# A change to a kernel

A Trainium2 kernel in raw Bass. Each change is traced through the code before it is run; then its result is given, and at the end why.

## The inputs

From the reference program:

~~~python
D_MODEL = 1024
BATCH = 1
SEQ = 256
DEPTH = 2
GRID_W = 64
CTX_LEN = 256
HEAD_DIM = 64
N_Q_HEADS = 12
N_KV_HEADS = 4
Q_PER_KV = N_Q_HEADS // N_KV_HEADS
ATTN_WIDTH = N_Q_HEADS * HEAD_DIM
KV_WIDTH = N_KV_HEADS * HEAD_DIM
N_FOURIER_GROUPS = 4
FOURIER_GROUP_DIM = 64
FOURIER_WIDTH = N_FOURIER_GROUPS * FOURIER_GROUP_DIM
MIX_WIDTH = ATTN_WIDTH + FOURIER_WIDTH
EVEN_IN_WIDTH = ATTN_WIDTH + 2 * KV_WIDTH + FOURIER_WIDTH
EVEN_SPLITS = (ATTN_WIDTH, ATTN_WIDTH + KV_WIDTH, ATTN_WIDTH + 2 * KV_WIDTH)
CONV_WIDTH = D_MODEL
CONV_K = 3
D_FF = 2816
N_EXPERTS = 8
TOP_K = 2
D_EXPERT = 3584
Q_BLOCK = 128
ROPE_THETA = 10000.0
ROPE_AXIS_DIM = HEAD_DIM // 2
NORM_EPS = 1e-6
N_EVEN = (DEPTH + 1) // 2
N_ODD = DEPTH // 2
kernel_name = 'hybrid_fourier_gqa_shortconv_moe_dit'
_drawn_inputs = setup_inputs
def setup_inputs(seed: int = 0) -> dict:
    key = jax.random.key(seed)
    ks = jax.random.split(key, 21)
    D = D_MODEL
    f32 = jnp.float32
    return {
        'x': jax.random.normal(ks[0], (BATCH, SEQ, D), f32),
        'c': jax.random.normal(ks[1], (BATCH, D), f32),
        'ctx': jax.random.normal(ks[2], (BATCH, CTX_LEN, D), f32),
        'c_ctx': jax.random.normal(ks[3], (D,), f32),
        'ada_w': _normal(ks[4], (DEPTH, D, 6 * D), D),
        'ada_b': 0.02 * jax.random.normal(ks[5], (DEPTH, 6 * D), f32),
        'norm_w': 1.0 + 0.05 * jax.random.normal(ks[6], (DEPTH, 4, D), f32),
        'e_w_in': _normal(ks[7], (N_EVEN, D, EVEN_IN_WIDTH), D),
        'e_q_gain': 1.0 + 0.05 * jax.random.normal(ks[8], (N_EVEN, HEAD_DIM), f32),
        'e_k_gain': 1.0 + 0.05 * jax.random.normal(ks[9], (N_EVEN, HEAD_DIM), f32),
        'e_w_out': _normal(ks[10], (N_EVEN, MIX_WIDTH, D), MIX_WIDTH),
        'e_ffn_gate': _normal(ks[11], (N_EVEN, D, D_FF), D),
        'e_ffn_up': _normal(ks[12], (N_EVEN, D, D_FF), D),
        'e_ffn_down': _normal(ks[13], (N_EVEN, D_FF, D), D_FF),
        'o_w_in': _normal(ks[14], (N_ODD, D, 3 * CONV_WIDTH), D),
        'o_conv_w': _normal(ks[15], (N_ODD, CONV_K, CONV_WIDTH), CONV_K),
        'o_w_out': _normal(ks[16], (N_ODD, CONV_WIDTH, D), CONV_WIDTH),
        'o_router': _normal(ks[17], (N_ODD, D, N_EXPERTS), D),
        'o_exp_gate': _normal(ks[18], (N_ODD, N_EXPERTS, D, D_EXPERT), D),
        'o_exp_up': _normal(ks[19], (N_ODD, N_EXPERTS, D, D_EXPERT), D),
        'o_exp_down': _normal(ks[20], (N_ODD, N_EXPERTS, D_EXPERT, D), D_EXPERT),
    }
def setup_inputs(seed=0):
    import zlib
    import numpy as np
    out = dict(_drawn_inputs(seed))
    spreads = {}
    factors = {'e_q_gain': 3.7, 'e_k_gain': 2.891}
    for name, (base, spread) in spreads.items():
        noise = np.random.default_rng([zlib.crc32(name.encode()), seed]).standard_normal(out[name].shape)
        drawn = base * np.exp(spread * noise) if base else spread * noise
        out[name] = jnp.asarray(drawn.astype(out[name].dtype))
    for name, factor in factors.items():
        out[name] = (out[name] * factor).astype(out[name].dtype)
    return out
~~~

## The kernel

This version passes the check below. Parts that the changes do not touch are left out, as marked.

~~~python
from contextlib import ExitStack
import numpy as np
import concourse.bass as bass
from concourse import mybir
P = 128
D = 1024
KD = D // P
SEQ = 256
TB = SEQ // P
CTX = 256
NKB = (SEQ + CTX) // P
HD = 64
# ... lines 13 to 17 left out
D_FF = 2816
NF = D_FF // P
E = 8
DE = 3584
NFE = DE // P
EPS = 1e-6
SCALE = HD ** -0.5
# ... lines 25 to 32 stand in the diff
HEAD_ORDER = [h for g in range(2) for i in range(3) for h in (6 * g + i, 6 * g + 3 + i)]
F32 = mybir.dt.float32
I32 = mybir.dt.int32
ALU = mybir.AluOpType
ACT = mybir.ActivationFunctionType
AX = mybir.AxisListType.X
ADA1_FROM = 3
def stream_order():
    order = [("mod", j) for j in range(4)] + [("win", j) for j in range(3)]
    ada0 = [("ada0", s, h) for s in range(4) for h in range(2)]
# ... lines 43 to 52 left out
    return order
ORDER = stream_order()
AT = {what: n for n, what in enumerate(ORDER)}
BASE = len(ORDER)
GU_UNITS = NFE // 2
PER_EXPERT = GU_UNITS + NFE // 4
UNITS = BASE + E * PER_EXPERT
# ... lines 60 to 66 stand in the diff
        def sb(name, shape, dt=F32):
            return ctx.enter_context(nc.sbuf_tensor(name, shape, dt))
        def sem(name):
            return ctx.enter_context(nc.semaphore(name))
        ring = sb("ring", [P, RING, UNIT])
        x = sb("x", [P, TB, D])
        hT = sb("hT", [P, KD, SEQ])
        xn = sb("xn", [P, TB, D])
        aT = sb("aT", [P, NFE * SEQ])
        hTe = sb("hTe", [P, KD, SEQ])
        acc = sb("acc", [P, 6 * D])
        gg = sb("gg", [P, 2, D])
        vec = sb("vec", [P, V_END])
        cst = sb("cst", [P, C_END])
        silu_c = sb("silu_c", [P, KD, 2])
        ab = sb("ab", [P, 5, 2, KD])
        mods0 = sb("mods0", [P, 2, KD, 2])
# ... lines 84 to 93 stand in the diff
        mod_part = xn[:, :, :].rearrange("p b (h n) -> p (b h) n", h=2)
        qT = hTe[:, 0:PAIRS, :]
        mixT = hT
        q_tok = aT[:, 0:1536].rearrange("p (b n) -> p b n", b=TB)
        k_tok = aT[:, 1536:2560].rearrange("p (b n) -> p b n", b=NKB)
        probs = aT[:, 0:2048].rearrange("p (r n) -> p r n", r=4)
        probsT = aT[:, 3584:5632].rearrange("p (r n) -> p r n", r=4)
        v_tok = aT[:, 2560:3584].rearrange("p (b n) -> p b n", b=NKB)
        f_tok = aT[:, 3584:4096].rearrange("p (b n) -> p b n", b=TB)
        dftL = aT[:, 4096:5120].rearrange("p (b n) -> p b n", b=TB)
        dftD = aT[:, 5120:5376].rearrange("p (b n) -> p b n", b=2)
        roped = aT[:, 5376:5888]
        rope_t = aT[:, 5888:6400].rearrange("p (w c b n) -> p w c b n", w=2, c=2, b=TB)
        gain_t = aT[:, 6400:6656].rearrange("p (w c n) -> p w c n", w=2, c=2)
        rotated = aT[:, 6656:7168]
        fA = [roped, rotated]
        red_rows = rotated
        gated = hTe[:, 0:4, :]
        gated_e = hT[:, 0:4, :].rearrange("p (r k) t -> p r k t", r=2)
        aT_e = aT[:, :].rearrange("p (u b n) -> p u b n", b=2, n=256)
        conv_in = hTe[:, :, :].rearrange("p k t -> p (k t)")[:, 0:2 * (SEQ + 2)].rearrange("p (r n) -> p r n", r=2)
        conv_c = hTe[:, 4:6, :]
# ... lines 116 to 121 stand in the diff
        iota, before = acc[:, 5632:5888], acc[:, 5888:6016]
        def small(a, n, w):
            return acc[:, 6016 + a:6016 + a + 2 * n].rearrange("p (b e) -> p b e", b=TB)[:, :, 0:w]
        logit, tmp8, first, second, chosen = (small(16 * i, 8, 8) for i in range(5))
        slot_of, weight_of = small(80, 9, 9), small(98, 9, 9)
        landed = [sem(f"landed{s}") for s in range(RING)]
        used = [sem(f"used{s}") for s in range(RING)]
        small_in, x_in_s, ctx_in_s, tables_in = sem("small_in"), sem("x_in"), sem("ctx_in"), sem("tables_in")
        rows_in, bias_in, late_in = sem("rows_in"), sem("bias_in"), sem("late_in")
        acc_zero, tables_ok, psum_zero, eps_ok = sem("acc_zero"), sem("tables_ok"), sem("psum_zero"), sem("eps_ok")
        silu_ok, mod_sums, mod_ok = sem("silu_ok"), sem("mod_sums"), sem("mod_ok")
        dchain, achain, pchain = sem("dve_chain"), sem("act_chain"), sem("pool_chain")
        root, xn_ok, xT_ok, x_ok = sem("root"), sem("xn_ok"), sem("xT_ok"), sem("x_ok")
        hT_act, hT_dve, raw_act, raw_dve = sem("hT_act"), sem("hT_dve"), sem("raw_act"), sem("raw_dve")
        proj, square, ssum, qk_root = sem("proj"), sem("square"), sem("ssum"), sem("qk_root")
        head_ok, v_ok = sem("head_ok"), sem("v_ok")
        kT_ps, kT_ok, fA_ps, fA_ok, qT_ps, qT_ok, f_ps, f_ok = (
            sem(n) for n in ("kT_ps", "kT_ok", "fA_ps", "fA_ok", "qT_ps", "qT_ok", "f_ps", "f_ok"))
        score, negmax, prob, probT_ps, probT_ok, pv, o_ok = (
            sem(n) for n in ("score", "negmax", "prob", "probT_ps", "probT_ok", "pv", "o_ok"))
        y_ps, kz_zero, norm_p, mod_rows, mod_part_ok = (
            sem(n) for n in ("y_ps", "kz_zero", "norm_p", "mod_rows", "mod_part_ok"))
        red_ps, red_ok, rows_ok, ada_acc = sem("red_ps"), sem("red_ok"), sem("rows_ok"), sem("ada_acc")
        gu_ps, silu_out, a_ok = sem("gu_ps"), sem("silu_out"), sem("a_ok")
        c_out, z_ok, conv_ps = sem("c_out"), sem("z_ok"), sem("conv_ps")
        logit_ps, exp_in, exp_out, chosen_ok, rank_ps, width_ok = (
            sem(n) for n in ("logit_ps", "exp_in", "exp_out", "chosen_ok", "rank_ps", "width_ok"))
        sel_ok, selw_ok, gather_ps, hTe_act, hTe_dve = (
            sem(n) for n in ("sel_ok", "selw_ok", "gather_ps", "hTe_act", "hTe_dve"))
# ... lines 151 to 156 stand in the diff
        def wait_landed(eng, what):
            n = AT[what]
            eng.wait_ge(landed[n % RING], 16 * (n // RING + 1))
        def used_up(ins, what):
            ins.then_inc(used[AT[what] % RING], 1)
        def pre_stat(norm, b):
            c = 4 * (TB * norm + b)
# ... lines 164 to 168 left out
        hstat = sb("hstat", [P, 3, 40])
        att = sb("att", [P, 3, TB * NQ])
        rt = sb("rt", [P, 8, TB])
# ... lines 172 to 178 left out
        def _(sp):
            sp.dma_start(vec[:, :], vecs).then_inc(small_in, 16)
            sp.dma_start(cst[:, :], consts).then_inc(small_in, 16)
# ... lines 182 to 185 left out
            with sp.Fori(1, UNITS // RING) as lap:
                for s in range(RING):
                    sp.wait_ge(used[s], lap)
                    sp.dma_start(ring[:, s, :], stream[lap * RING + s, :, :]).then_inc(landed[s], 16)
            for s in range(UNITS % RING):
                sp.wait_ge(used[s], UNITS // RING)
                sp.dma_start(ring[:, s, :], stream[UNITS - UNITS % RING + s, :, :]).then_inc(landed[s], 16)
        @block.gpsimd
        def _(pool):
            pool.memset(acc[:, 0:4096], 0.0).then_inc(pchain, 1)
# ... lines 196 to 198 left out
            pool.dma_start(gain_t.rearrange("p w c n -> p (w c n)"), gains.to_broadcast([P, 256])).then_inc(tables_in, 16)
            pool.wait_ge(pchain, 1)
            pool.dma_start(acc[0:1, 0:4096], ada_b[0:1, 2048:6144]).then_inc(bias_in, 16)
            for i in range(2):
                pool.dma_start(gg[:, i, :], norm_w[2 * i + 1:2 * i + 2, :].to_broadcast([P, D])).then_inc(rows_in, 16)
            pool.wait_ge(proj, 4)
            pool.memset(kz, 0.0).then_inc(kz_zero, 1)
            pool.wait_ge(red_ps, 6)
            pool.wait_ge(score, TB * NQ)
            pool.wait_ge(f_ps, 1)
# ... lines 209 to 219 stand in the diff
            def link(ins):
                links[0] += 1
                ins.then_inc(achain, 1)
                act.wait_ge(achain, links[0])
            def rms(src, junk, st, n):
                link(act.activation(junk, src, ACT.Square, accum_out=st[0]))
                act.activation(st[1], st[0], ACT.Sqrt, bias=eps[:, 0:1], scale=1.0 / n).then_inc(root, 1)
# ... lines 227 to 231 left out
            for b in range(TB):
                rms(x[:, b, :], xn[:, b, :], pre_stat(0, b), D)
# ... lines 234 to 265 left out
            for j in range(2):
                for a in range(2):
                    rows = slice(a * HD, (a + 1) * HD)
                    act.activation(kz[rows, 2 * j + a, :], ps[rows, j, :], ACT.Copy).then_inc(kT_ok, 1)
# ... lines 270 to 302 left out
            for j in range(NF):
                act.wait_ge(gu_ps, j + 1)
                act.activation(gated[:, j % 4, :], ps[:, j % 4, 0:SEQ], ACT.Silu).then_inc(silu_out, 1)
            post_pre(1, 3)
            for j in range(KD):
# ... lines 308 to 310 left out
                act.activation(conv_c[:, j % 2, :], ps[:, 2 * (j % 2), SEQ:2 * SEQ], ACT.Copy).then_inc(c_out, 1)
# ... lines 312 to 314 left out
            def take_gather(count):
                for k in range(KD // 2):
                    if k % 2 == 0:
                        act.wait_ge(gather_ps, count + k // 2 + 1)
                    act.activation(hTe[:, k, :], ps[:, k // 2, (k % 2) * SEQ:(k % 2 + 1) * SEQ], ACT.Identity,
                                   bias=ab[:, 4, 1, k:k + 1], scale=ab[:, 4, 0, k:k + 1]).then_inc(hTe_act, 1)
# ... lines 321 to 323 left out
            which = act.alloc_register("act_which")
            act.reg_load(widths, widths_at[0:1, 0:1])
            with act.Fori(0, E) as e:
                act.reg_alu(which, widths, 7, ALU.bitwise_and)
                act.reg_alu(widths, widths, 3, ALU.logical_shift_right)
                def take_turned(u):
                    act.wait_ge(eT_ps, e * GU_UNITS + u + 1)
                    act.activation(aT_e[:, u, :, :].rearrange("p b n -> p (b n)"), ps[:, 6 + u % 2, :],
                                   ACT.Copy).then_inc(eT_ok, 1)
                def silu_units(wide):
                    for u in range(GU_UNITS):
                        act.wait_ge(e_ps, e * GU_UNITS + u + 1)
                        q = 2 * (u % 2)
                        act.activation(gated_e[:, u % 2, :, :], ps[:, q:q + 2, 0:SEQ], ACT.Silu).then_inc(e_silu, 1)
                        if u and not wide:
                            take_turned(u - 1)
                        if u == 5:
                            act.wait_ge(selT_ps, e + 1)
                            act.activation(selT[:, :, :].rearrange("p b t -> p (b t)"), ps[:, 4, :],
                                           ACT.Copy).then_inc(selT_ok, 1)
                    if wide:
                        act.sem_inc(eT_ok, GU_UNITS)
                    else:
                        take_turned(GU_UNITS - 1)
                with act.If_lt(which, WIDE):
# ... lines 349 to 359 stand in the diff
                rms(y_sum[:, b, :], xn[:, b, :], post_stat(3, b), D)
            for b in range(TB):
                act.wait_ge(x_ok, 3 * TB + b + 1)
                act.dma_start(out[b * P:(b + 1) * P, :], x[:, b, :]).then_inc(stored, 16)
            act.wait_ge(stored, 16 * TB)
        @block.vector
        def _(dve):
            links = [0]
            def link(ins):
                links[0] += 1
                ins.then_inc(dchain, 1)
                dve.wait_ge(dchain, links[0])
# ... lines 372 to 374 left out
            def norm_rows(src, dst, st):
# ... lines 376 to 378 left out
                dve.tensor_scalar(dst, src, st[2], None, ALU.mult).then_inc(xn_ok, 1)
# ... lines 380 to 402 left out
            for k in range(KD):
                dve.tensor_scalar(hT[:, k, :], hT[:, k, :], ab[:, 0, 0, k:k + 1], ab[:, 0, 1, k:k + 1],
                                  ALU.mult, ALU.add).then_inc(hT_dve, 1)
            def ada_unit(layer, s, h, parts=range(4), cols=slice(0, D)):
# ... lines 407 to 422 left out
                dve.wait_ge(used[n % RING], n // RING + 1)
                dve.sem_inc(ada_acc, 1)
            def head_block(blk):
# ... lines 426 to 433 left out
                dve.tensor_reduce(hcols(0, blk), heads, AX, ALU.add).then_inc(ssum, 1)
# ... lines 435 to 438 left out
                if 2 <= blk < NKB:
                    dve.tensor_tensor(heads, heads, gain_t[:, 1, 0:1, :].to_broadcast([P, nh, HD]),
                                      ALU.mult).then_inc(head_ok, 1)
# ... lines 442 to 451 left out
                dve.tensor_tensor(dst, roped[:, 0:nh * HD], rotated[:, 0:nh * HD], ALU.add).then_inc(head_ok, 1)
                dve.wait_ge(head_ok, blk + 1)
# ... lines 454 to 467 left out
            for n in range(TB * NQ + 6):
# ... lines 469 to 473 left out
                if 0 <= m < TB * NQ:
                    dve.wait_ge(prob, m + 1)
                    link(dve.reciprocal(att[:, 2, m:m + 1], att[:, 1, m:m + 1]))
                    dve.tensor_scalar(probs[:, m % 4, :], probs[:, m % 4, :], att[:, 2, m:m + 1], None,
                                      ALU.mult).then_inc(norm_p, 1)
                if n < TB * NQ:
                    unit, half, k = 3 + n // 8, (n // 4) % 2, n % 4
# ... lines 481 to 486 left out
            def gate_half(i, bank):
                half = gg[:, i // 2, (i % 2) * BANK:(i % 2 + 1) * BANK]
                dve.tensor_tensor(half, half, ps[:, bank, :], ALU.mult).then_inc(red_ok, 1)
            def rows_out(bank):
                dve.tensor_copy(red_rows, ps[:, bank, :]).then_inc(rows_ok, 1)
            def factors(pre, bank, g):
                def blocks(a):
# ... lines 494 to 496 left out
                dve.scalar_tensor_tensor(out=blocks(ab[:, pre, 0, :]), in0=src[:, 2:4, :], scalar=1.0,
                                         in1=blocks(vec[:, V_G + KD * g:V_G + KD * (g + 1)]), op0=ALU.add,
                                         op1=ALU.mult).then_inc(red_ok, 1)
# ... lines 500 to 509 left out
            def post_pre(post, pre):
                for b in range(TB):
# ... lines 512 to 517 left out
                    dve.tensor_tensor(x[:, b, :], x[:, b, :], xn[:, b, :], ALU.add).then_inc(x_ok, 1)
                    norm_rows(x[:, b, :], xn[:, b, :], pre_stat(pre, b))
                    dve.wait_ge(xT_ok, TB * pre + b + 1)
                    for k in range(KD // 2, KD):
                        dve.tensor_scalar(hT[:, k, b * P:(b + 1) * P], ps[:, 5 + 2 * b, (k % 4) * P:(k % 4 + 1) * P],
                                          ab[:, pre, 0, k:k + 1], ab[:, pre, 1, k:k + 1], ALU.mult,
                                          ALU.add).then_inc(hT_dve, 1)
            post_pre(0, 2)
            units1 = [(s, h) for s in range(6) for h in range(2)]
            for j in range(NF):
                dve.wait_ge(silu_out, j + 1)
                dve.tensor_tensor(aT[:, j * SEQ:(j + 1) * SEQ], gated[:, j % 4, :], ps[:, j % 4, SEQ:2 * SEQ],
                                  ALU.mult).then_inc(a_ok, 1)
# ... lines 531 to 542 left out
            for j in range(KD):
# ... lines 544 to 553 left out
                dve.tensor_tensor(aT[:, j * SEQ:(j + 1) * SEQ], conv_s[:, r, :], ps[:, 2 * r, 0:SEQ],
                                  ALU.mult).then_inc(z_ok, 1)
# ... lines 556 to 563 left out
            for i in range(4):
                dve.memset(y_sum[:, i // 2, (i % 2) * BANK:(i % 2 + 1) * BANK], 0.0).then_inc(comb_ok, 1)
# ... lines 566 to 569 left out
            def rb(i):
                return rt[:, i, :].unsqueeze(2).to_broadcast([P, TB, E])
            revb = rev.unsqueeze(1).to_broadcast([P, TB, E])
            dve.wait_ge(logit_ps, 1)
            link(dve.tensor_copy(logit, ps[:, 0, 0:TB * E].rearrange("p (b e) -> p b e", b=TB)))
            def top(values, mask, i):
                link(dve.tensor_reduce(rt[:, i, :], values, AX, ALU.max))
                link(dve.tensor_tensor(mask, values, rb(i), ALU.is_equal))
                link(dve.tensor_tensor(mask, mask, revb, ALU.mult))
                link(dve.tensor_reduce(rt[:, 2, :], mask, AX, ALU.max))
                link(dve.tensor_tensor(mask, revb, rb(2), ALU.is_equal))
            top(logit, first, 0)
            link(dve.scalar_tensor_tensor(out=tmp8, in0=first, scalar=-3.0e38, in1=logit, op0=ALU.mult, op1=ALU.add))
            top(tmp8, second, 1)
            dve.tensor_tensor(chosen, first, second, ALU.add).then_inc(chosen_ok, 1)
            dve.tensor_tensor(rt[:, 3, :], rt[:, 1, :], rt[:, 0, :], ALU.subtract).then_inc(exp_in, 1)
            dve.wait_ge(exp_out, 1)
# ... lines 587 to 597 stand in the diff
            link(dve.tensor_scalar(slot_of[:, :, 0:E], slot_of[:, :, 0:E], -1.0, None, ALU.add))
            count = ps[0:1, 2, 0:E]
            wsum = hstat[0:1, 0, 0:E]
            link(dve.tensor_scalar(wsum, count, float(WIDTHS[0]), None, ALU.is_gt))
            for w in WIDTHS[1:-1]:
                link(dve.scalar_tensor_tensor(out=wsum, in0=count, scalar=float(w), in1=wsum, op0=ALU.is_gt, op1=ALU.add))
            link(dve.tensor_tensor(wsum, wsum, pow8, ALU.mult))
            link(dve.tensor_reduce(hstat[0:1, 1, 0:1], wsum, AX, ALU.add))
            dve.tensor_copy(widths_at[:, :], hstat[0:1, 1, 0:1]).then_inc(width_ok, 1)
            def select(e, weighted):
                for b in range(TB):
                    at = slot_of[:, b, bass.ds(e, 1)]
                    if weighted:
                        last = dve.tensor_scalar(selw[:, b, :], iota, at, weight_of[:, b, bass.ds(e, 1)],
                                                 ALU.is_equal, ALU.mult)
                    else:
                        last = dve.tensor_scalar(sel[:, b, :], iota, at, None, ALU.is_equal)
                last.then_inc(selw_ok if weighted else sel_ok, 1)
            def take_gather(count):
                for k in range(KD // 2, KD):
                    if k % 2 == 0:
                        dve.wait_ge(gather_ps, count + k // 2 + 1)
                    dve.tensor_scalar(hTe[:, k, :], ps[:, k // 2, (k % 2) * SEQ:(k % 2 + 1) * SEQ],
                                      ab[:, 4, 0, k:k + 1], ab[:, 4, 1, k:k + 1], ALU.mult,
                                      ALU.add).then_inc(hTe_dve, 1)
# ... lines 623 to 631 stand in the diff
                    dve.tensor_tensor(aT_e[:, u, :, :], gated_e[:, u % 2, :, :], ps[:, q:q + 2, SEQ:2 * SEQ],
                                      ALU.mult).then_inc(e_a, 1)
# ... lines 634 to 644 stand in the diff
                    dve.tensor_tensor(part, part, ps[:, 4 + i, :], ALU.add).then_inc(comb_ok, 1)
            for b in range(TB):
                st = post_stat(3, b)
                roots[0] += 1
                dve.wait_ge(root, roots[0])
                link(dve.reciprocal(st[2], st[1]))
                link(dve.scalar_tensor_tensor(out=xn[:, b, :], in0=y_sum[:, b, :], scalar=st[2],
                                              in1=gg[:, 1, :], op0=ALU.mult, op1=ALU.mult))
                dve.tensor_tensor(x[:, b, :], x[:, b, :], xn[:, b, :], ALU.add).then_inc(x_ok, 1)
        @block.tensor
        def _(pe):
            def turn_rows(src, bank0, order):
                for b in range(TB):
                    pe.wait_ge(xn_ok, order * TB + b + 1)
# ... lines 659 to 707 left out
            pe.wait_ge(head_ok, 4)
# ... lines 709 to 722 left out
            pe.wait_ge(head_ok, 8)
# ... lines 724 to 770 left out
            for i in range(2):
                pe.matmul(ps[:, i, :], ones, acc[:, i * BANK:(i + 1) * BANK], start=True, stop=True).then_inc(red_ps, 1)
# ... lines 773 to 779 left out
            def columns(bank):
# ... lines 781 to 785 left out
            def turn(pre, b, before=None):
                pe.wait_ge(xn_ok, TB * pre + b + 1)
# ... lines 788 to 793 left out
            def wait_hT(pre, b, k):
                half = KD // 2
                pe.wait_ge(hT_act if k < half else hT_dve, KD + KD * (pre - 2) + half * b + k % half + 1)
# ... lines 797 to 843 left out
            for j in range(4):
                gu_products(j, P, SEQ, ("gu", 0) if j == 2 else None).then_inc(gu_ps, 1)
            for j in range(4, NF):
# ... lines 847 to 849 left out
                gu_products(j, 0, SEQ, None if j % 2 else ("gu", j // 2 - 1)).then_inc(gu_ps, 1)
                if j == 5:
                    pe.wait_ge(ada_acc, 8)
                    for i in range(2):
                        c = 3 * D + i * BANK
                        pe.matmul(ps[:, 4 + i, :], ones, acc[:, c:c + BANK], start=True, stop=True).then_inc(red_ps, 1)
# ... lines 856 to 865 left out
            def conv_products(i, t0, t1):
                j, part = i // 3, i % 3
                w = slot(("owin", i // 4)).rearrange("p (f k n) -> p f k n", f=4, k=KD)
                bank, c = (2 * (j % 2) + 1, 0) if part == 2 else (2 * (j % 2), part * SEQ)
# ... lines 870 to 899 left out
            def gates_conv():
                pe.wait_ge(z_ok, KD)
                for i in range(4):
                    c = (5 if i >= 2 else 2) * D + (i % 2) * BANK
                    pe.matmul(ps[:, i, :], ones, acc[:, c:c + BANK], start=True, stop=True).then_inc(red_ps, 1)
# ... lines 905 to 912 left out
            for b in range(TB):
                if b == 1:
                    turn(4, 1)
                for k in range(KD):
                    wait_hT(4, b, k)
                    last = pe.matmul(ps[:, 0, b * E:(b + 1) * E], hT[:, k, b * P:(b + 1) * P], router[:, k, :],
                                     start=(k == 0), stop=(k == KD - 1))
                    if (b, k) == (0, 0):
                        used_up(last, ("owout", 1))
            last.then_inc(logit_ps, 1)
            pe.wait_ge(chosen_ok, 1)
            pe.wait_ge(late_in, 16)
            pe.matmul(ps[:, 1, 0:E], before, chosen[:, 0, :], start=True, stop=True)
            pe.matmul(ps[:, 1, E:2 * E], ones, chosen[:, 0, :], start=True, stop=False)
# ... lines 927 to 948 stand in the diff
                pe.reg_alu(which, widths, 7, ALU.bitwise_and)
                pe.reg_alu(widths, widths, 3, ALU.logical_shift_right)
            def enter_arm(name):
                for i, width in enumerate(WIDTHS[:-1]):
                    pe.br_eq(which, i, on_true=f"arm{width}", on_false=f"{name}_not{width}")
                    nc.switch_bb(f"{name}_not{width}")
                pe.br(f"arm{WIDTHS[-1]}")
            def is_wide(width):
                return WIDTHS.index(width) >= WIDE
            def wide_steps(width):
                return [(b, g, k) for b in range(2) for g in range(2) for k in range(KD)] if is_wide(width) else []
            def done_before(width, u):
                if not is_wide(width) and any(n == 32 for _, n in BLOCKS[width]):
                    return [] if u % 2 else [u - 2, u - 1] if u else []
                return [u - 1] if u else []
            def turn(e, width, u):
                pe.wait_ge(e_a, e * GU_UNITS + u + 1)
                if u >= 2:
                    pe.wait_ge(eT_ok, e * GU_UNITS + u - 1)
# ... lines 968 to 974 left out
            def gate_up(e, width):
                for u in range(GU_UNITS):
                    landed_of(e, u)
                    if u >= 2:
                        pe.wait_ge(e_a, e * GU_UNITS + u - 1)
                    done, count = done_before(width, u), 0
                    for b, g, k in wide_steps(width):
# ... lines 982 to 984 left out
                        if count < len(done):
                            last.then_inc(used[(BASE + done[count]) % RING], 1)
                        count += 1
                    for b, (s0, n) in enumerate([] if is_wide(width) else BLOCKS[width]):
                        tiles = P // n
                        if tiles == 4 and u % 2 == 0:
                            continue
                        bank = 2 * (u % 2) + b
                        for k in range(KD):
                            for r in range(tiles):
# ... lines 995 to 1001 left out
                                if count < len(done):
                                    last.then_inc(used[(BASE + done[count]) % RING], 1)
                                count += 1
# ... lines 1005 to 1007 left out
                    if u and not is_wide(width):
                        turn(e, width, u - 1)
                    if u == 5:
                        pe.wait_ge(selw_ok, e + 1)
                        for b, (s0, n) in enumerate(BLOCKS[width]):
                            for t in range(TB):
                                for r in range(P // n):
                                    last = pe.matmul(ps[n * r:n * (r + 1), 4, b * SEQ + t * P:b * SEQ + (t + 1) * P],
                                                     selw[:, t, s0:s0 + n], ident, start=True, stop=True)
                        last.then_inc(selT_ps, 1)
# ... lines 1018 to 1059 stand in the diff
            next_width()
            enter_arm("first")
            for width in WIDTHS:
                with nc.body(f"arm{width}", parent=program, valid_engines=on_pe):
                    e = pe.snap(at, min_val=0, max_val=E - 1)
                    pe.wait_ge(hTe_act, e * 4 + 4)
                    pe.wait_ge(hTe_dve, e * 4 + 4)
# ... lines 1067 to 1081 stand in the diff
                    enter_arm(f"after{width}")
            nc.switch_bb("experts_done", parent=program)
def kernel(**inputs):
    import concourse.bacc as bacc
    from concourse.bass_utils import run_bass_kernel_spmd
    a = {k: np.ascontiguousarray(v) for k, v in inputs.items()}
    f32 = np.float32
    stream = np.empty((UNITS, P, UNIT), f32)
    ada_w = a["ada_w"].reshape(2, KD, P, 6, D)
    cols = [h * HD + i for h in HEAD_ORDER for i in range(HD)]
    w_in = a["e_w_in"][0]
    w_in = np.concatenate([w_in[:, AW:AW + 2 * KW], w_in[:, cols], w_in[:, AW + 2 * KW:]], axis=1)
    w_out = np.concatenate([a["e_w_out"][0][cols], a["e_w_out"][0][AW:]], axis=0)
    def rows(w, j):
# ... lines 1096 to 1100 left out
    for n, (kind, *j) in enumerate(ORDER):
        if kind == "mod":
            half = ada_w[0, :, :, j[0] // 2, (j[0] % 2) * BANK:(j[0] % 2 + 1) * BANK]
# ... lines 1104 to 1106 left out
        elif kind in ("ada0", "ada1"):
# ... lines 1108 to 1122 left out
    for e in range(E):
        for j in range(GU_UNITS):
            gu = gate_up(a["o_exp_gate"][0, e], a["o_exp_up"][0, e], j)
            stream[BASE + e * PER_EXPERT + j] = gu.transpose(2, 1, 0, 3, 4).reshape(P, UNIT)
        for j in range(NFE // 4):
            stream[BASE + e * PER_EXPERT + GU_UNITS + j] = rows(a["o_exp_down"][0, e], j)
    def by_channel(v):
        return np.moveaxis(v.reshape(*v.shape[:-1], KD, P), -1, 0)
    vecs = np.concatenate([
        by_channel(np.stack([a["c"][0], a["c_ctx"]])).transpose(0, 2, 1).reshape(P, -1),
        by_channel(a["ada_b"][0, :2 * D].reshape(2, D)).reshape(P, -1),
        by_channel(a["norm_w"][:, [0, 2]]).reshape(P, -1),
        by_channel(a["o_conv_w"][0]).reshape(P, -1),
        a["o_router"][0].reshape(KD, P, E).transpose(1, 0, 2).reshape(P, -1)], axis=1)
    assert vecs.shape[1] == V_END
# ... lines 1138 to 1144 stand in the diff
    ang = np.stack([(pos // GRID_W).astype(f32)[:, None] * freq, (pos % GRID_W).astype(f32)[:, None] * freq], axis=1)
    cos, sin = np.cos(ang.astype(np.float64)), np.sin(ang.astype(np.float64))
    rope = np.stack([np.stack([cos, cos], axis=2), np.stack([-sin, sin], axis=2)]).reshape(2, TB, P, HD)
    rope = rope.transpose(2, 0, 1, 3).reshape(P, -1)
    rope = np.stack([rope * SCALE, rope], axis=1).reshape(P, -1).astype(f32)
    t = 2 * np.pi * np.outer(pos, pos) / SEQ
    g = 2 * np.pi * np.outer(np.arange(FG), np.arange(FG)) / FG
    over_t = np.concatenate([np.cos(t), np.sin(t)], axis=1).reshape(TB, P, 2 * SEQ).transpose(1, 0, 2) / SEQ ** 0.5
    over_g = np.concatenate([np.kron(np.eye(2), np.cos(g)), -np.kron(np.eye(2), np.sin(g))], axis=1) / FG ** 0.5
    dft = np.concatenate([over_t.reshape(P, -1), over_g], axis=1).astype(f32)
    swap = np.arange(HD).reshape(2, 2, 16)[:, ::-1].reshape(-1)
    gains = np.concatenate([a["e_q_gain"][0], a["e_q_gain"][0][swap], a["e_k_gain"][0], a["e_k_gain"][0][swap]])[None]
# ... lines 1157 to 1168 left out
~~~

## The check

Each version is built for the chip and then run in the instruction-level simulator with its race detector on. The run must end, and the outputs must be finite and agree with the reference within bounds. A version can fail by a data race, a semaphore race, a deadlock, NaN or inf, wrong values, a read of memory that it has not written, or a refusal by the build. The simulator fills memory that was never written with NaN and refuses most reads of bytes that still belong to an earlier tile.

## Change 1, to the kernel above

~~~diff
--- before.py
+++ after.py
@@ -25,8 +25,10 @@
 RING = 7
 UNIT = 4096
 BANK = 512
+PART = 256
 WIDTHS = (64, 96, 128, 144, 160, 192, 256)
 WIDE = 2
+TURN_AFTER = 3
 BLOCKS = {64: [(0, 64)], 96: [(0, 64), (64, 32)], 128: [(0, 128)], 144: [(0, 128), (128, 32)],
           160: [(0, 128), (128, 32)],
           192: [(0, 128), (128, 64)], 256: [(0, 128), (128, 128)]}
@@ -60,7 +62,7 @@
 assert PER_EXPERT % RING == 0 and len(WIDTHS) <= 8
 LAPS = PER_EXPERT // RING
 V_C, V_B0, V_G, V_CONV, V_ROUTER, V_END = 0, 16, 32, 64, 88, 152
-C_ID, C_ONE, C_REV, C_PICK, C_ROWS, C_POW, C_END = 0, 128, 256, 264, 266, 270, 278
+C_ID, C_ONE, C_REV, C_PICK, C_ROWS, C_POW, C_ROW0, C_END = 0, 128, 256, 264, 266, 270, 278, 286
 def build(nc, stream, x_in, ctx_in, vecs, consts, rope, dft, gains, ada_b, norm_w, late, out):
     ctx = ExitStack()
     with ctx:
@@ -84,10 +86,14 @@
         stat = sb("stat", [P, 128])
         eps = sb("eps", [P, 1])
         widths_at = sb("widths_at", [1, 1], I32)
+        row_of = sb("row_of", [P, TB * 2])
+        row_at = sb("row_at", [P, TB * 2], I32)
+        rows_of_experts = nc.dram_tensor("rows_of_experts", (E * SEQ, D), F32).ap()
         ps = ctx.enter_context(nc.psum_tensor("ps", [P, 8, BANK], F32))
         ident, ones, rev = cst[:, C_ID:C_ID + P], cst[:, C_ONE:C_ONE + P], cst[:, C_REV:C_REV + E]
         pick, pick_rows = cst[:, C_PICK:C_PICK + 2], cst[:, C_ROWS:C_ROWS + 4]
         pow8 = cst[0:1, C_POW:C_POW + E]
+        row0 = cst[:, C_ROW0:C_ROW0 + E]
         ctx_x = hTe[:, :, :].rearrange("p k t -> p (k t)").rearrange("p (b d) -> p b d", b=TB)
         hTc = acc[:, 4096:6144].rearrange("p (k t) -> p k t", k=KD)
         kz = acc[:, 4096:6144].rearrange("p (j t) -> p j t", j=NKV)
@@ -116,6 +122,7 @@
         conv_s = hTe[:, 6:8, :]
         y_sum = acc[:, 0:2048].rearrange("p (b d) -> p b d", b=TB)
         y_slot = acc[:, 2048:4096].rearrange("p (b d) -> p b d", b=2)
+        zeros = aT[:, 5632:6656]
         sel = acc[:, 4096:4608].rearrange("p (b s) -> p b s", b=TB)
         selw = acc[:, 4608:5120].rearrange("p (b s) -> p b s", b=TB)
         selT = acc[:, 5120:5632].rearrange("p (b t) -> p b t", b=2)
@@ -151,6 +158,8 @@
         e_ps, e_silu, e_a, eT_ps, eT_ok, selT_ps, selT_ok, ye_ps, ye_act, ye_dve, comb_ps, comb_ok = (
             sem(n) for n in ("e_ps", "e_silu", "e_a", "eT_ps", "eT_ok", "selT_ps", "selT_ok", "ye_ps", "ye_act", "ye_dve",
                              "comb_ps", "comb_ok"))
+        rows_zero, rows_at_ok, rows_out_s, rows_back = (
+            sem(n) for n in ("rows_zero", "rows_at_ok", "rows_out", "rows_back"))
         stored = sem("stored")
         def slot(what):
             return ring[:, AT[what] % RING, :]
@@ -209,11 +218,31 @@
             pool.memset(acc[:, :], 0.0).then_inc(pchain, 1)
             pool.wait_ge(pchain, 2)
             pool.dma_start(acc[0:1, :], ada_b[1:2, :]).then_inc(bias_in, 16)
+            pool.wait_ge(head_ok, 8)
+            pool.memset(zeros, 0.0).then_inc(pchain, 1)
+            pool.wait_ge(pchain, 3)
+            pool.dma_start(rows_of_experts.rearrange("(p r) d -> p r d", p=P),
+                           zeros.unsqueeze(1).to_broadcast([P, E * SEQ // P, D])).then_inc(rows_zero, 16)
             pool.wait_ge(x_ok, 2 * TB)
             for i in range(2):
                 pool.dma_start(gg[:, i, :], norm_w[4 + 2 * i + 1:4 + 2 * i + 2, :].to_broadcast([P, D])).then_inc(rows_in, 16)
             pool.wait_ge(red_ps, 13)
             pool.dma_start(acc[:, 5632:6016], late).then_inc(late_in, 16)
+            pool.wait_ge(rows_zero, 16)
+            pool.wait_ge(xn_ok, 5 * TB)
+            pool.wait_ge(rows_at_ok, 1)
+            for b in range(TB):
+                for j in range(2):
+                    pool.indirect_dma_start(
+                        out=rows_of_experts, in_=xn[:, b, :], in_offset=None,
+                        out_offset=bass.IndirectOffsetOnAxis(ap=row_at[:, 2 * b + j:2 * b + j + 1], axis=0),
+                    ).then_inc(rows_out_s, 16)
+            pool.wait_ge(rows_out_s, 16 * 2 * TB)
+            for e in range(E):
+                n = min(e + 1, E - 1)
+                pool.wait_ge(gather_ps, 4 * (e + 1))
+                pool.dma_start(xn[:, :, :], rows_of_experts[n * SEQ:(n + 1) * SEQ, :].rearrange(
+                    "(b p) d -> p b d", p=P)).then_inc(rows_back, 16)
         @block.scalar
         def _(act):
             links = [0]
@@ -349,11 +378,10 @@
                     silu_units(False)
                 with act.Else():
                     silu_units(True)
-                act.wait_ge(ye_ps, e + 1)
-                for b in range(2):
+                take_gather(e * 4 + 4)
+                for b in (1, 0):
+                    act.wait_ge(ye_ps, e * 4 + 4 - 2 * b)
                     act.activation(y_slot[:, b, 0:BANK], ps[:, 4 + 2 * b, :], ACT.Copy).then_inc(ye_act, 1)
-                with act.If(e < E - 1):
-                    take_gather(e * 4 + 4)
             act.activation(stat[:, 127:128], eps[:, 0:1], ACT.Sqrt)
             for b in range(TB):
                 act.wait_ge(comb_ok, 4 * E + 2 * b + 2)
@@ -587,11 +615,11 @@
             link(dve.tensor_scalar(rt[:, 5, :], rt[:, 4, :], 1.0, None, ALU.add))
             link(dve.reciprocal(rt[:, 6, :], rt[:, 5, :]))
             link(dve.tensor_tensor(rt[:, 7, :], rt[:, 4, :], rt[:, 6, :], ALU.mult))
-            link(dve.tensor_tensor(first, first, rb(6), ALU.mult))
-            link(dve.tensor_tensor(second, second, rb(7), ALU.mult))
+            link(dve.tensor_tensor(logit, first, rb(6), ALU.mult))
+            link(dve.tensor_tensor(tmp8, second, rb(7), ALU.mult))
             link(dve.memset(weight_of, 0.0))
             link(dve.memset(slot_of, -1.0))
-            link(dve.tensor_tensor(weight_of[:, :, 0:E], first, second, ALU.add))
+            link(dve.tensor_tensor(weight_of[:, :, 0:E], logit, tmp8, ALU.add))
             dve.wait_ge(rank_ps, 1)
             link(dve.scalar_tensor_tensor(out=slot_of[:, :, 0:E], in0=ps[:, 1, 0:TB * E].rearrange("p (b e) -> p b e", b=TB),
                                           scalar=1.0, in1=chosen, op0=ALU.add, op1=ALU.mult))
@@ -623,9 +651,14 @@
             select(0, False)
             select(0, True)
             take_gather(0)
+            link(dve.tensor_tensor(logit, slot_of[:, :, 0:E], row0.unsqueeze(1).to_broadcast([P, TB, E]), ALU.add))
+            link(dve.tensor_tensor(first, first, logit, ALU.mult))
+            link(dve.tensor_tensor(second, second, logit, ALU.mult))
+            at = row_of.rearrange("p (b j) -> p b j", j=2)
+            link(dve.tensor_reduce(at[:, :, 0], first, AX, ALU.add))
+            link(dve.tensor_reduce(at[:, :, 1], second, AX, ALU.add))
+            dve.tensor_copy(row_at[:, :], row_of[:, :]).then_inc(rows_at_ok, 1)
             with dve.Fori(0, E) as e:
-                dve.wait_ge(gather_ps, e * 4 + 4)
-                select(e + 1, False)
                 for u in range(GU_UNITS):
                     dve.wait_ge(e_silu, e * GU_UNITS + u + 1)
                     q = 2 * (u % 2)
@@ -634,11 +667,10 @@
                     if u == 7:
                         dve.wait_ge(selT_ps, e + 1)
                         select(e + 1, True)
-                dve.wait_ge(ye_ps, e + 1)
-                for b in range(2):
+                take_gather(e * 4 + 4)
+                for b in (1, 0):
+                    dve.wait_ge(ye_ps, e * 4 + 3 - 2 * b)
                     dve.tensor_copy(y_slot[:, b, BANK:2 * BANK], ps[:, 5 + 2 * b, :]).then_inc(ye_dve, 1)
-                with dve.If(e < E - 1):
-                    take_gather(e * 4 + 4)
                 for i in range(4):
                     dve.wait_ge(comb_ps, e * 4 + i + 1)
                     part = y_sum[:, i // 2, (i % 2) * BANK:(i % 2 + 1) * BANK]
@@ -927,22 +959,28 @@
             pe.matmul(ps[:, 1, E:2 * E], before, chosen[:, 1, :], start=False, stop=True)
             pe.matmul(ps[0:1, 2, 0:E], ones[:, 0:1], chosen[:, 0, :], start=True, stop=False)
             pe.matmul(ps[0:1, 2, 0:E], ones[:, 0:1], chosen[:, 1, :], start=False, stop=True).then_inc(rank_ps, 1)
-            def gather(e, columns, before=None):
+            def gather():
                 for j in range(4):
                     for i in range(2):
                         for b in range(TB):
-                            last = pe.matmul(ps[:, j, i * SEQ:i * SEQ + columns],
-                                             xn[:, b, (2 * j + i) * P:(2 * j + i + 1) * P],
-                                             sel[:, b, 0:columns], start=(b == 0), stop=(b == TB - 1))
-                            if (j, i, b) == (0, 0, 0) and before is not None:
-                                last.then_inc(used[before], 1)
+                            last = pe.matmul(ps[:, j, i * SEQ:(i + 1) * SEQ], xn[:, b, (2 * j + i) * P:(2 * j + i + 1) * P],
+                                             sel[:, b, :], start=(b == 0), stop=(b == TB - 1))
+                    last.then_inc(gather_ps, 1)
+            def turn_expert(e):
+                pe.wait_ge(rows_back, e * 16 + 16)
+                pe.wait_ge(e_a, e * GU_UNITS + GU_UNITS)
+                for j in range(4):
+                    for i in range(2):
+                        for b in range(TB):
+                            last = pe.transpose(ps[:, j, i * SEQ + b * P:i * SEQ + (b + 1) * P],
+                                                xn[:, b, (2 * j + i) * P:(2 * j + i + 1) * P], ident)
                     last.then_inc(gather_ps, 1)
             def landed_of(e, i):
                 n = BASE + i
                 pe.wait_ge(landed[n % RING], e * (16 * LAPS) + 16 * (n // RING + 1))
                 return n % RING
             pe.wait_ge(sel_ok, 1)
-            gather(0, SEQ)
+            gather()
             on_pe, program = {pe.engine}, nc.cur_bb.parent
             widths, which, at = (pe.alloc_register(f"pe_{n}") for n in ("widths", "which", "expert"))
             def next_width():
@@ -1018,42 +1056,59 @@
             def down(e, width):
                 pe.wait_ge(selT_ok, e + 1)
                 done, count = done_before(width, GU_UNITS), 0
+                blocks = list(enumerate(BLOCKS[width]))
+                final = NFE // 4 - 1
                 for d in range(NFE // 4):
                     s = landed_of(e, GU_UNITS + d)
                     pe.wait_ge(e_a if is_wide(width) else eT_ok, e * GU_UNITS + 2 * d + 2)
                     w = ring[:, s, :].rearrange("p (f n) -> p f n", f=4)
-                    for b, (s0, n) in enumerate(BLOCKS[width]):
+                    if d == final and len(blocks) * 2 - (blocks[-1][1][1] < P) < 4:
+                        pe.sem_inc(ye_ps, 4 - len(blocks) * 2 + (blocks[-1][1][1] < P))
+                    for b, (s0, n) in (blocks[::-1] if d == final else blocks):
                         tiles = P // n
                         if d == 0 and b == 1 and not is_wide(width):
                             pe.wait_ge(eT_ok, (e + 1) * GU_UNITS)
-                        for h in range(2):
+                        for h in ((1, 0) if d == final else (0, 1)) if tiles == 1 else (0,):
+                            bank = 2 * b + h
                             for f in range(4):
-                                j, r = 4 * d + f, f % tiles
+                                j = 4 * d + f
                                 u = j // 2 if tiles < 4 else 2 * d + 1
                                 c = n * (f % 2 if tiles < 4 else f)
                                 a_T = aT_e[:, u, b, c:c + n]
                                 if is_wide(width):
                                     a_T = aT_e[:, j // 2, j % 2, s0:s0 + n]
-                                last = pe.matmul(ps[n * r:n * (r + 1), 4 + 2 * b + h, :], a_T,
-                                                 w[:, f, h * BANK:(h + 1) * BANK],
-                                                 start=(j < tiles), stop=(j >= NFE - tiles))
-                                if count < len(done):
-                                    last.then_inc(used[(BASE + done[count]) % RING], 1)
-                                count += 1
-                        if d < NFE // 4 - 1 and b == len(BLOCKS[width]) - 1:
+                                for half in (h,) if tiles == 1 else (0, 1):
+                                    r = half * (tiles // 2) + f % (tiles // 2) if tiles > 1 else 0
+                                    last = pe.matmul(ps[n * r:n * (r + 1), 4 + bank, :], a_T,
+                                                     w[:, f, half * BANK:(half + 1) * BANK],
+                                                     start=(j < max(1, tiles // 2)), stop=(j >= NFE - max(1, tiles // 2)))
+                                    if count < len(done):
+                                        last.then_inc(used[(BASE + done[count]) % RING], 1)
+                                    count += 1
+                            if d == final:
+                                last.then_inc(ye_ps, 2 if (b, width) == (1, 96) else 1)
+                        if d < final and b == len(blocks) - 1:
                             last.then_inc(used[s], 1)
                         if d == 0 and b == 0 and not is_wide(width):
                             turn(e, width, GU_UNITS - 1)
-                last.then_inc(ye_ps, 1)
+                    if d == TURN_AFTER:
+                        turn_expert(e)
                 if is_wide(width):
                     pe.sem_inc(eT_ps, GU_UNITS)
-            def combine(blocks):
-                for i in range(4):
-                    for b in range(blocks):
-                        last = pe.matmul(ps[:, 4 + i, :], selT[:, b, (i // 2) * P:(i // 2 + 1) * P],
-                                         y_slot[:, b, (i % 2) * BANK:(i % 2 + 1) * BANK],
-                                         start=(b == 0), stop=(b == blocks - 1))
-                    last.then_inc(comb_ps, 1)
+            def combine(e, width):
+                pe.wait_ge(ye_act, e * 2 + 2)
+                pe.wait_ge(ye_dve, e * 2 + 2)
+                blocks = BLOCKS[width]
+                for b, (s0, n) in enumerate(blocks):
+                    for i in range(4):
+                        t, h = i // 2, i % 2
+                        rows, y0 = (slice(0, P), h * BANK) if n == P else (slice(64 * h, 64 * (h + 1)), 0)
+                        last = pe.matmul(ps[:, 4 + i, :], selT[rows, b, t * P:(t + 1) * P],
+                                         y_slot[rows, b, y0:y0 + BANK], start=(b == 0), stop=(b == len(blocks) - 1))
+                        if b == 0 and i == 0:
+                            last.then_inc(used[(BASE + PER_EXPERT - 1) % RING], 1)
+                        elif b == len(blocks) - 1 and i:
+                            last.then_inc(comb_ps, 2 if i == 1 else 1)
             pe.wait_ge(width_ok, 1)
             pe.reg_load(widths, widths_at[0:1, 0:1])
             pe.reg_mov(at, 0)
@@ -1067,15 +1122,7 @@
                     gate_up(e, width)
                     next_width()
                     down(e, width)
-                    with pe.If(e < E - 1):
-                        pe.wait_ge(sel_ok, e + 2)
-                        with pe.If_lt(which, WIDTHS.index(P) + 1):
-                            gather(e + 1, P, (BASE + PER_EXPERT - 1) % RING)
-                        with pe.Else():
-                            gather(e + 1, SEQ, (BASE + PER_EXPERT - 1) % RING)
-                    pe.wait_ge(ye_act, e * 2 + 2)
-                    pe.wait_ge(ye_dve, e * 2 + 2)
-                    combine(len(BLOCKS[width]))
+                    combine(e, width)
                     pe.reg_alu(at, at, 1, ALU.add)
                     pe.br_lt(at, E, on_true=f"after{width}", on_false="experts_done")
                     nc.switch_bb(f"after{width}")
@@ -1138,7 +1185,7 @@
     consts = np.concatenate([np.eye(P), np.ones((P, P)), np.tile(E - np.arange(E), (P, 1)),
                              np.arange(P)[:, None] % 32 == np.arange(2),
                              np.arange(P)[:, None] == 32 * np.arange(4),
-                             np.tile(8.0 ** np.arange(E), (P, 1))], axis=1).astype(f32)
+                             np.tile(8.0 ** np.arange(E), (P, 1)), np.tile(SEQ * np.arange(E), (P, 1))], axis=1).astype(f32)
     late = np.concatenate([np.tile(np.arange(SEQ), (P, 1)), np.triu(np.ones((P, P)), 1)], axis=1).astype(f32)
     pos = np.arange(SEQ)
     freq = (10000.0 ** (-np.arange(16, dtype=f32) / f32(16))).astype(f32)
~~~

### Trace

1. Hunks in order.
- Constants: PART, TURN_AFTER = 3, and an 8-column `C_ROW0` in cst.
- New tensors: `row_of`, `row_at` and DRAM `rows_of_experts` [2048, 1024].
- `zeros` = aT[:, 5632:6656]; four new semaphores.
- Pool: memset of zeros, zero-fill DMA, four scatters, eight loads back into xn.
- ACT: `take_gather` moves ahead of the y copies; `ye_ps` now counts 4 per expert.
- DVE router: weights go through logit/tmp8, and a row index is computed.
- DVE loop: the `gather_ps` wait and `select(e + 1, False)` go; y copies are reordered.
- PE: `gather()` for expert 0 only, `turn_expert`, new row layout in `down`, `combine` by row halves.
- Host consts: 8 added columns.

2. Constants: 128+128+8+2+4+8 = 278, plus 8 = 286 = C_END. The column order matches, so row0 holds 256*e.

3. Space, in bytes per partition.
- ring 114688; x, hT, xn, hTe, gg 5*8192 = 40960; aT 28672; acc 24576. Sum 208896.
- vec 608, cst 1144, silu_c 64, ab 320, mods0 128, stat 512, hstat 480, att 288, rt 64, eps 4, widths 4, row_of and row_at 32. Total 212544, against about 208 KiB.
- The visible sum fits. Lines 164 to 168 and 172 to 178 are not printed, so the total may not be complete. Growth is only 64 bytes.

4. Row numbers. Are `first` and `second` still one-hot? `top` ends with `revb == rb(2)`, and the weights now go to logit/tmp8, so the masks survive. `slot_of` is the rank for chosen experts, and adding row0 gives rank + 256e, at most 2047. The masked sum picks one value, exact in fp32. All rows are distinct across tokens and choices, so the scatters hit disjoint rows. Every step is linked, and `row_at` is written before `rows_at_ok`.

5. DRAM order. Zero-fill completion is waited (`rows_zero`, 16) before the scatters, and `rows_out_s` 64 before the first load. The scatters read xn after `xn_ok` 10, which counts five norms of two blocks. Unused rows stay zero and are therefore finite.

6. xn reuse.
- e=0: Pool waits `gather_ps` 4, so PE has finished `gather()`, then loads rows 256..511. `turn_expert(0)` waits rows_back 16 and raises gather_ps to 8.
- e=3: Pool waits 16 and loads expert 4; `turn_expert(3)` waits 64.
- e=7: Pool waits 32, reloads expert 7, and rows_back reaches 128, which `turn_expert(7)` waits. gather_ps ends at 36.
- The final ACT `rms` into xn follows comb_ok 4E+2. No cycle and no overwrite appears.

7. PSUM 0..3 in `turn_expert`: it waits `e_a` (e+1)*14, so DVE has read the last unit, and ACT's silu read precedes that. hTe is rewritten after `gather_ps` increments that follow gate_up on PE. The next arm waits hTe_act and hTe_dve 4(e+2), closing banks and hTe.

8. `ye_ps`, width 256: the final order is bank 7, 6, 5, 4, giving 1, 2, 3, 4. DVE waits 4e+1 (bank 7) and 4e+3 (bank 5); ACT waits 4e+2 (bank 6) and 4e+4 (bank 4). These match.
- Width 64: sem_inc 3, then +1 at bank 4.
- Width 96: sem_inc 1, bank 6 gives +2, bank 4 gives +1.
- Width 128: sem_inc 2, then banks 5 and 4.
- Widths 144, 160, 192: sem_inc 1, then banks 6, 5, 4.
- Each sums to 4. Do the early sequencer increments expose writes in flight? They release only reads of unused banks, whose last writes were already read (`eT_ok`, or the previous combine before `e_a`). The values are stale but finite, and combine ignores them.

9. Accumulation. n=64: r = half, start at j=0, stop at j=27. n=32: r = 2*half + f%2, start at j<2, stop at j>=26. Quadrants are disjoint, and the clear works by bank × quadrant per the Trainium skill's PSUM page. selT repeats by P/n, so rows 64h..64h+63 sum the right partials, with both operands on the same rows. Banks differ between i values.

10. `combine` counters: i=1 adds 2 and i=2, 3 add 1, so 4 per expert. The used increment sits on b=0, i=0, after every matmul reading the last down slot. An extra one for e=7 meets no wait. Printed DVE waits 4e+1..4e+4 are met after the matching banks.

11. `zeros` before its memset: it overlaps roped (5632:5888), rope_t and gain_t. `head_ok` 8 and the earlier `f_ps` 1, red_ps 6 and score 24 precede it. The loop that writes fA is not printed. The FFN writes 22*256 = 5632 columns, stopping exactly below zeros.

12. `zeros` after its memset: who waits for the zero-fill's read before those columns are overwritten? aT_e unit u starts at 512u: unit 11 is 5632:6144 and unit 12 is 6144:6656, exactly zeros. DVE writes them for e=0 with `tensor_tensor(aT_e[:, u, :, :], ...)` after only `e_silu` 12 and 13. Those come from `e_ps`, from PE gate_up, with waits on hTe_act 4, hTe_dve 4, landed, e_a and eT_ok.
- `rows_zero` is waited only by Pool. What Pool does afterwards (scatters, loads) reaches PE first through `rows_back` in `turn_expert(0)`, at d=3 of `down`, after all 14 units.
- Could `late_in` carry the order? PE waits late_in 16, and that DMA is issued later on the same Pool queue. The Trainium skill's DMA page says a later descriptor's completion on one queue of one engine shows earlier ones finished reading, but nothing orders DMAs across engines, and the ordering to rely on is the completion semaphore. So there is physical cover for reads if both spread over the same engines, but no semaphore path from this DMA to DVE.

13. Remaining: the four scatters share a DRAM tensor with nothing between them, but their rows are disjoint (step 4). `then_inc(..., 2)` on a matmul is a new form; the skill states compute semaphores by 1, without naming a refusal.

14. Weighing: arithmetic, counts and banks close. The exposed place is the zero-fill's SBUF read against DVE's expert-0 writes of units 11 and 12, ordered by no wait on `rows_zero`. A detector that follows completion semaphores would report it on every schedule; one that credits queue order through `late_in` would let the version pass. The likelier forecast is a data race there.

Verdict before the run: it fails with a data race (chance of passing: 48 in 100).

### Result

The version passed the check. It also gave the right result on a Trainium2 chip.

## Why change 1 passed

A near version failed with a data race:

~~~text
PsumBankConflict: PSUM bank conflict (core 0): PE WRITE(ps) and the earlier PE WRITE(ps) both use PSUM bank 4, partitions 0-31, and nothing orders them: the earlier instruction is PE instruction #2301 and engine PE is only synchronized with PE instructions through #2296. PSUM collision: two Tensor Engine matmuls from different row tiles (stationary operands at SBUF partitions 0 and 32, tiling mode 32x128) write the same PSUM bank quadrant (partitions 0-127 and 0-127) without ordering. The PE array runs different row tiles of one tiling mode concurrently; on trn2 this is NRT error 1004 (PSUM_COLLISION) at 4 or more fp32 columns per matmul and silently wrong sums at 1-2 columns.
[cut]
~~~

From that version to this one (the hunks that bear on the fault; one other is left out):

~~~diff
--- before.py
+++ after.py
@@ -33,10 +33,4 @@
           160: [(0, 128), (128, 32)],
           192: [(0, 128), (128, 64)], 256: [(0, 128), (128, 128)]}
-COMBINE = {
-    128: [(t, 0, h, 0, 512) for t in range(2) for h in range(2)],
-    64: [(t, r, r, 0, 512) for t in range(2) for r in range(2)],
-    32: [(t, r, r // 2, r % 2 * 256, 256) for t, r in
-         ((0, 0), (0, 2), (1, 1), (1, 3), (0, 1), (0, 3), (1, 0), (1, 2))],
-}
 HEAD_ORDER = [h for g in range(2) for i in range(3) for h in (6 * g + i, 6 * g + 3 + i)]
 F32 = mybir.dt.float32
@@ -1085,8 +1078,9 @@
                                 if is_wide(width):
                                     a_T = aT_e[:, j // 2, j % 2, s0:s0 + n]
-                                for r in range(tiles):
-                                    c = (h + r) * cols
-                                    last = pe.matmul(ps[n * r:n * (r + 1), 4 + bank, 0:cols], a_T, w[:, f, c:c + cols],
-                                                     start=(j == 0), stop=(j == NFE - 1))
+                                for half in (h,) if tiles == 1 else (0, 1):
+                                    r = half * (tiles // 2) + f % (tiles // 2) if tiles > 1 else 0
+                                    last = pe.matmul(ps[n * r:n * (r + 1), 4 + bank, :], a_T,
+                                                     w[:, f, half * BANK:(half + 1) * BANK],
+                                                     start=(j < max(1, tiles // 2)), stop=(j >= NFE - max(1, tiles // 2)))
                                     if count < len(done):
                                         last.then_inc(used[(BASE + done[count]) % RING], 1)
@@ -1107,15 +1101,13 @@
                 blocks = BLOCKS[width]
                 for b, (s0, n) in enumerate(blocks):
-                    pieces = COMBINE[n]
-                    for i, (t, r, half, c, cols) in enumerate(pieces):
-                        rows = slice(n * r, n * (r + 1))
-                        y0 = half * BANK if n == P else 0
-                        last = pe.matmul(ps[:, 4 + 2 * t + half, c:c + cols], selT[rows, b, t * P:(t + 1) * P],
-                                         y_slot[rows, b, y0:y0 + cols],
-                                         start=(b == 0), stop=(b == len(blocks) - 1 and i >= len(pieces) - 4))
+                    for i in range(4):
+                        t, h = i // 2, i % 2
+                        rows, y0 = (slice(0, P), h * BANK) if n == P else (slice(64 * h, 64 * (h + 1)), 0)
+                        last = pe.matmul(ps[:, 4 + i, :], selT[rows, b, t * P:(t + 1) * P],
+                                         y_slot[rows, b, y0:y0 + BANK], start=(b == 0), stop=(b == len(blocks) - 1))
                         if b == 0 and i == 0:
                             last.then_inc(used[(BASE + PER_EXPERT - 1) % RING], 1)
-                        elif b == len(blocks) - 1 and i > len(pieces) - 4:
-                            last.then_inc(comb_ps, 2 if i == len(pieces) - 3 else 1)
+                        elif b == len(blocks) - 1 and i:
+                            last.then_inc(comb_ps, 2 if i == 1 else 1)
             pe.wait_ge(width_ok, 1)
             pe.reg_load(widths, widths_at[0:1, 0:1])
~~~

The likeliest break is `combine`, where 32- and 64-row blocks become matmuls over part of the contraction rows. The message and the Trainium skill's PSUM page give the deciding rule: different row tiles of one tiling mode must not write one bank and quadrant without ordering.

In the near version, `COMBINE[32]` has (0, 0, 0, 0, 256) at i=0 and (0, 1, 0, 256, 256) at i=4. Both write bank `4 + 2 * t + half` = 4, from rows 0-31 and 32-63. These fit the message's operands at partitions 0 and 32. They are the only entries of `COMBINE[32]` that write bank 4, so they are the pair, although the later id is not printed. Disjoint columns do not help.

Here `rows` is `slice(64 * h, 64 * (h + 1))` and the bank is `4 + i`, with `h = i % 2`. Banks 4 and 6 receive only rows 0-63, and banks 5 and 7 only rows 64-127. Width 96 keeps the same h per bank across both blocks.

The sum stays complete because `down` places r as `half * (tiles // 2) + f % (tiles // 2)`. Both 32-row partials of one output half lie in one 64-row group, and selT repeats every n rows. For widths 144, 160 and 192 a 128-row matmul comes first. That is another tiling mode, and the run reported no conflict.

The trace in hindsight. Step 12 went wrong in "no semaphore path from this DMA to DVE". Pool issues the zero-fill and later the `late` DMA. PE does `pe.wait_ge(late_in, 16)` before the matmul that increments `rank_ps`, and DVE waits `rank_ps` before any expert unit. So the claim in step 12 of "no semaphore path from this DMA to DVE" is false, and the forecast of a data race in step 14 falls with it.

Both transfers have 128 partitions outermost, so each uses 16 engines on Pool's queue. By the skill's DMA page, each engine's increment is a strongly ordered write that lands after that engine's earlier writes, and a completed later descriptor shows earlier ones have finished reading. Full `late_in` therefore covers the read of `zeros`. Step 12 cited the second fact, then set it aside. That the detector credits this path is likely, given the pass. The row-tile conflict of the near version is also absent here.

Step 9 closed the combine with "Banks differ between i values". It never asked whether two row tiles could meet in one bank, within a block or from b=0 to b=1. Writing out (rows, bank) for i = 0..3 shows one h per bank.

To carry over. When matmuls contract over 32- or 64-row slices, list the row tile and PSUM bank of each and check that no bank quadrant gets two row tiles of one mode unordered. Before calling a DMA's SBUF read unordered, follow later full completions on the same queue and engines to the engine that overwrites it.
